# A change to a kernel

A Trainium2 kernel in raw Bass. Each change is traced through the code before it is run; then its result is given, and at the end why.

## The inputs

From the reference program:

~~~python
D_MODEL = 1024
BATCH = 1
SEQ = 512
DEPTH = 2
N_MEM = 256
EPS = 1e-6
MLA_HEADS = 8
MLA_Q_RANK = 384
MLA_KV_RANK = 256
MLA_NOPE = 64
MLA_ROPE = 32
MLA_V = 64
ROPE_BASE = 10000.0
Q_BLOCK = 128
HG_HEADS = 4
HG_KEY = 128
HG_VAL = 128
HG_CHUNK = 64
HG_KW = HG_HEADS * HG_KEY
HG_VW = HG_HEADS * HG_VAL
GM_GROUPS = 4
GM_GROUP_CH = 128
GM_CHUNK = 128
GM_WIDTH = GM_GROUPS * GM_GROUP_CH
X_HEADS = 4
X_HEAD_DIM = D_MODEL // X_HEADS
D_FF = -(-8 * D_MODEL // (3 * 256)) * 256
IN_SIZES = (MLA_Q_RANK, MLA_KV_RANK, MLA_ROPE,
            HG_KW, HG_KW, HG_VW, HG_VW,
            2 * GM_WIDTH,
            3 * D_MODEL)
IN_WIDTH = sum(IN_SIZES)
kernel_name = "hybrid_mla_hgrn2_gmlp_block"
_drawn_inputs = setup_inputs
def setup_inputs(seed: int = 0) -> dict:
    key = jax.random.key(seed)
    ks = iter(jax.random.split(key, 40))
    f32 = jnp.float32
    def w(shape, fan_in):
        return jax.random.normal(next(ks), shape, f32) * fan_in ** -0.5
    def gain(shape):
        return 1.0 + 0.05 * jax.random.normal(next(ks), shape, f32)
    L = DEPTH
    x = jax.random.normal(next(ks), (BATCH, SEQ, D_MODEL), f32)
    mem = jax.random.normal(next(ks), (BATCH, N_MEM, D_MODEL), f32)
    offset = jax.random.randint(next(ks), (BATCH, 1), 0, 1024, dtype=jnp.int32)
    positions = offset + jnp.arange(SEQ, dtype=jnp.int32)[None, :]
    return {
        "x": x, "mem": mem, "positions": positions,
        "mix_norm": gain((L, D_MODEL)),
        "w_in": w((L, D_MODEL, IN_WIDTH), D_MODEL),
        "mla_q_norm": gain((L, MLA_Q_RANK)),
        "mla_w_uq": w((L, MLA_Q_RANK, MLA_HEADS * (MLA_NOPE + MLA_ROPE)), MLA_Q_RANK),
        "mla_kv_norm": gain((L, MLA_KV_RANK)),
        "mla_w_ukv": w((L, MLA_KV_RANK, MLA_HEADS * (MLA_NOPE + MLA_V)), MLA_KV_RANK),
        "hg_lower_bounds": 0.5 * jax.random.normal(next(ks), (L, HG_KW), f32),
        "hg_head_norm": gain((L, HG_VAL)),
        "gm_ln_g": gain((L, GM_WIDTH)),
        "gm_ln_b": 0.02 * jax.random.normal(next(ks), (L, GM_WIDTH), f32),
        "gm_w_s": w((L, GM_GROUPS, GM_CHUNK, GM_CHUNK), GM_CHUNK),
        "gm_b_s": 1.0 + 0.02 * jax.random.normal(next(ks), (L, GM_GROUPS, GM_CHUNK), f32),
        "w_branch_a": w((L, MLA_HEADS * MLA_V, D_MODEL), MLA_HEADS * MLA_V),
        "w_branch_b": w((L, HG_VW, D_MODEL), HG_VW),
        "w_branch_c": w((L, GM_WIDTH, D_MODEL), GM_WIDTH),
        "w_mix_out": w((L, D_MODEL, D_MODEL), D_MODEL),
        "xa_norm": gain((L, D_MODEL)),
        "mem_norm": gain((L, D_MODEL)),
        "xa_w_q": w((L, D_MODEL, D_MODEL), D_MODEL),
        "xa_w_kv": w((L, D_MODEL, 2 * D_MODEL), D_MODEL),
        "xa_w_o": w((L, D_MODEL, D_MODEL), D_MODEL),
        "ffn_norm": gain((L, D_MODEL)),
        "ffn_w_in": w((L, D_MODEL, 2 * D_FF), D_MODEL),
        "ffn_w_out": w((L, D_FF, D_MODEL), D_FF),
        "final_norm": gain((D_MODEL,)),
    }
def setup_inputs(seed=0):
    import zlib
    import numpy as np
    out = dict(_drawn_inputs(seed))
    spreads = {}
    factors = {'mla_q_norm': 8.0,
     'mla_kv_norm': 6.441,
     'hg_lower_bounds': 12.187,
     'gm_ln_g': 3.35,
     'gm_ln_b': 8.0,
     'gm_b_s': 6.175,
     'xa_norm': 8.0,
     'mem_norm': 5.479}
    for name, (base, spread) in spreads.items():
        noise = np.random.default_rng([zlib.crc32(name.encode()), seed]).standard_normal(out[name].shape)
        drawn = base * np.exp(spread * noise) if base else spread * noise
        out[name] = __import__('jax').numpy.asarray(drawn.astype(out[name].dtype))
    for name, factor in factors.items():
        out[name] = (out[name] * factor).astype(out[name].dtype)
    return out
~~~

## The kernel

This version passes the check below. Parts that the changes do not touch are left out, as marked.

~~~python
from contextlib import ExitStack
import numpy as np
import concourse.bass as bass
from concourse import mybir
F32 = mybir.dt.float32
F32R = mybir.dt.float32r
BF16 = mybir.dt.bfloat16
I32 = mybir.dt.int32
ALU = mybir.AluOpType
ACT = mybir.ActivationFunctionType
AX = mybir.AxisListType
P = 128
DM, T, L, NM = 1024, 512, 2, 256
EPS = 1e-6
KT = DM // P
TT = T // P
QR, KVR, NOPE, ROPE, VD, HA = 384, 256, 64, 32, 64, 8
HG, CH = 4, 32
NCH = T // CH
XH, XD = 4, 256
FF = 2816
FT = FF // P
O_CQ, O_CKV = 0, QR
O_KR = O_CKV + KVR
O_HQ = O_KR + ROPE
O_HF, O_HI, O_HG = O_HQ + 512, O_HQ + 1024, O_HQ + 1536
O_GU = O_HQ + 2048
O_GV = O_GU + 512
O_GATE = O_GV + 512
NEG = -1e30
VECS = [("mix_norm", 8, L), ("final_norm", 8, 1), ("xa_norm", 8, L), ("mem_norm", 8, L), ("ffn_norm", 8, L), ("mla_q_norm", 3, L),
        ("mla_kv_norm", 2, L), ("hg_head_norm", 1, L), ("gm_ln_g", 4, L), ("gm_ln_b", 4, L),
        ("hg_lower_bounds", 4, L)]
VROW, VCUR, VN = {}, {}, {}
# ... lines 35 to 38 left out
    _c += _k
VROWS, VCOLS = _r, _c
LEVELS = [16, 8, 4, 2, 1]
NL = len(LEVELS)
CUM, SUF = NL, NL + 1
C_ID, C_TRI, C_IDB, C_NEGB, C_SEG = 0, P, 2 * P, 5 * P // 2, 3 * P
C_MASK = C_SEG
C_FREQ = C_MASK + (NL + 1) * CH
CCOLS = C_FREQ + 2
TABLES = 4
def constants():
    c = np.zeros((P, CCOLS), np.float32)
    i = np.arange(P)
    c[:, C_ID:C_ID + P] = np.eye(P)
    half = ROPE // 2
    c[:, C_TRI:C_TRI + P] = i[:, None] <= i[None, :]
    for c0, v in ((C_IDB, np.eye(P)), (C_NEGB, np.where(i[None, :] > i[:, None], NEG, 0.0))):
        halves = (v.astype(np.float32).view(np.uint32) >> 16).astype(np.uint16)
        c[:, c0:c0 + P // 2] = halves.view(np.float32)
    ms, mt = i[:, None] % CH, np.arange(CH)[None, :]
    for n, h in enumerate(LEVELS):
        c[:, C_MASK + n * CH:C_MASK + (n + 1) * CH] = (ms // (2 * h) == mt // (2 * h)) & ((ms // h) % 2 == 0) & ((mt // h) % 2 == 1)
    c[:, C_MASK + NL * CH:C_MASK + (NL + 1) * CH] = ms == mt
    freq = (10000.0 ** (-np.arange(0, ROPE, 2) / ROPE)).astype(np.float32)
    c[:, C_FREQ] = freq[i % half]
    c[:, C_FREQ + 1] = np.where(i % ROPE < half, -1.0, 1.0)
    return c
PART_OF = [(3,), (0, 1), (2,)]
PARTS = 3 * HA // 4
def part(s):
    return s // 3, PART_OF[s % 3]
def key_blocks(blocks):
    return [(kb, [i for i in blocks if i >= kb]) for kb in range(max(blocks) + 1)]
def plan():
    u = lambda name, j=0: ("u", name, j)
    p = [("sqs_last",), u("gv", 0), u("gv", 1), ("lb",), u("gv", 2), u("gv", 3), ("norm", "mix"), u("hf", 0), ("f_0", 0), ("spread",), ("angle", 0), ("gm_mean",), ("gm_ws",)]
    p += [u("gu", 0), ("f_1", 0), ("gm_var",), u("gu", 1), ("gm_sum",), ("f_2", 0), u("gu", 2), ("f_3", 0), u("gu", 3), ("hg_b", 0), ("gm_mix",), u("hq", 0)]
    p += [("angle", 1), u("hg", 0), ("hg_m", 0), ("hg_q", 0), u("hi", 0), u("hi", 1), u("hi", 2), ("sin",), u("hi", 3)]
    for h in range(HG):
        n = h + 1
        more = n < HG
        nxt = [u("hf", n), u("hq", n), u("hg", n)] if more else [u("cq", 0), u("cq", 1), u("cq", 2)]
        p += [u("gate_c", 2 * h)] + ([("hg_out", h - 1), ("hg_q", h), u("y_c", 2 * h), ("hg_rs", h - 1), nxt[0]] if h else [u("y_c", 2 * h), nxt[0]])
        p += [("hg_attn", h, 0)] + ([("f_0", n)] if more else []) + [u("gate_c", 2 * h + 1), ("hg_attn", h, 1)]
        p += ([("f_1", n)] if more else []) + [nxt[1]] + ([("hg_norm", h - 1)] if h else []) + [("hg_state", h)] + ([("f_2", n)] if more else [])
        p += [u("y_c", 2 * h + 1)] + ([("hg_ob", h - 1)] if h else []) + ([("f_3", n), ("hg_b", n)] if more else [])
        p += [nxt[2], ("hg_m", n)] if more else [nxt[2], u("gate_b", 0), ("hg_out", h)]
    p += [("cq_split",), u("ckv", 0), ("norm_q",), ("hg_rs", HG - 1), u("ckv", 1), u("kr"), u("qr"), ("norm_kv",), ("hg_norm", HG - 1)]
    p += [("kr_rot",), u("qn", 0), ("rkv",), ("q_rot", 0), ("hg_ob", HG - 1), ("q_rot", 1), u("kn"), u("v"), u("qn", 1), u("gate_b", 1)]
    f = [x for h in range(8) for x in (u("y_b", h), u("gate_b", h + 2) if h < 6 else u("gate_a", h - 6))]
    for s in range(PARTS):
# ... lines 90 to 104 left out
PLAN = plan()
READERS_PLAN = list(PLAN)
# ... lines 107 to 109 left out
UNITS = [s[1:] for s in PLAN if s[0] == "u"]
UNIT_AT = {s: n for n, s in enumerate(UNITS)}
NU = len(UNITS)
FO_KT = [8, 8, 6]
GATES = [u for u in UNITS if u[0][:5] == "gate_"]
GATE_AT = {u: i for i, u in enumerate(GATES)}
Y_OF = [("y_" + u[0][-1], u[1]) for u in GATES]
NS, NR = 4, 3
LEFT_OUT = UNIT_AT[("y_b", 3)]
PLACE = [n + (n >= LEFT_OUT) for n in range(NU)]
assert (NU + 1) % NS == 0 and (NU + 1) % NR == 0
def user(place):
    return place - (place >= LEFT_OUT)
def freed(n):
    places = [PLACE[n] + NS] + ([PLACE[n] + 1 + NS] if PLACE[n] + 1 == LEFT_OUT else [])
    return [user(q) for q in places if q != LEFT_OUT and user(q) < NU]
TOKEN_MAJOR = ("gv", "hi")
PRODUCTS = {"qn": 2, "qr": 2, "kn": 4, "v": TT}
TRANSFERS = {"qn": QR // P, "qr": QR // P, "kn": KVR // P, "v": KVR // P}
def last_of(name, j):
    return ("u", name, j * PRODUCTS[name] + PRODUCTS[name] - 1) if name in PRODUCTS else ("u", name, j)
# ... lines 131 to 146 left out
def build(nc, a, out, known):
# ... lines 148 to 151 left out
    with ExitStack() as ctx:
        sems = {}
        def sem(name):
            if name not in sems:
                sems[name] = ctx.enter_context(nc.semaphore(name))
            return sems[name]
        for e in ("tensor", "vector", "scalar", "gpsimd"):
            sem(e + "_done")
        def did(engine, *step):
            count[engine] = count.get(engine, 0) + 1
            counted["mark"][step] = (engine, phase[0], count[engine])
            return sem(engine + "_done"), 1
        def after(l, *step):
            engine, of, n = mark.get(step, ("tensor", "before", 1))
            s = sem(engine + "_done")
            if of == "before":
                return s, n
            b, t = base.get(engine, 1), total.get(engine, 1)
            if of == "after":
                return s, b + L * t + n
            if phase[0] == "after":
                return s, b + (L - 1) * t + n
            return s, l * t + (b + n)
        def own(l, engine):
            n = count.get(engine, 0)
            s = sem(engine + "_done")
            if phase[0] == "before":
                return s, n
            b, t = base.get(engine, 1), total.get(engine, 1)
            return (s, l * t + (b + n)) if phase[0] == "layer" else (s, b + L * t + n)
        def before(l, *step):
            engine, _, n = mark.get(step, ("tensor", "before", 1))
            b, t = base.get(engine, 1), total.get(engine, 1)
            return sem(engine + "_done"), l * t + max(b + n - t, 1)
        def earlier(l, engine):
            b, t = base.get(engine, 1), total.get(engine, 1)
            return sem(engine + "_done"), l * t + b
        def starts(engine):
            phase[0] = "before"
            count[engine] = 0
        def layers(engine):
            counted["base"][engine] = count[engine]
            phase[0] = "layer"
            count[engine] = 0
        def ends(engine):
            counted["total"][engine] = count[engine]
            phase[0] = "after"
            count[engine] = 0
        TILE = 2048
        start = (nc.sbuf_base + 31) // 32 * 32
        def at(name, tile, shape, dt=F32):
            return nc.alloc_sbuf_tensor_at(name, shape, dt, offset=start + int(tile * TILE))
# ... lines 204 to 208 left out
        wL = at("wL", 38, [P, NS, 1024], F32R)
        mask = at("mask", 48, [P, NL + 1, CH])
        cosT = at("cosT", 49.75, [P, T])
        sinT = at("sinT", 50.75, [P, T])
# ... lines 213 to 228 left out
        B0 = 53.625
        acc = at("acc", B0, [P, 8, T])
        RA, RB, RC = B0 + 8, B0 + 16, B0 + 24
        gate = at("gate", RC, [P, 2, T])
        ytmp = at("ytmp", RC + 2, [P, T])
        sqs = at("sqs", RC + 3, [P, T])
        sq = at("sq", RC + 4, [P, 2, T])
        rstd = at("rstd", RC + 6, [P, T])
        csq = at("csq", RC + 4, [P, T])
        rkv = at("rkv", RC + 5, [P, T])
        spare = at("spare", RC + 7, [P, T])
        W = RC + 8
        rh = at("rh", W + 24.75, [P, T])
        gv = at("gv", B0, [P, TT, T])
        gu = at("gu", B0 + 4, [P, 4, T])
        gwT = at("gwT", RB + 4, [P, 4, P])
        gsum = at("gsum", RB + 5, [P, T])
        gws = at("gws", RB + 6, [P, 4, P])
        gbs = at("gbs", RB + 7, [P, 4, P])
        gcH = at("gcH", RA, [P, 4, T], F32R)
        gcL = at("gcL", RA + 4, [P, 4, T], F32R)
        hkq = at("hkq", W, [P, 2, 2, T])
        hk, hq = hkq[:, :, 0, :], hkq[:, :, 1, :]
        hsg = at("hsg", W + 4, [P, 2, T])
        hvt = [at("hvt" + str(i), place, [P, HG * P]) for i, place in enumerate((W + 6, W + 7, RC + 6, RC + 7))]
        gsums = at("gsums", 47, [P, T])
        restart = at("restart", 48.375, [P, T])
        t0 = at("t0", W + 11, [P, T])
        t1 = at("t1", W + 12, [P, T])
        t2 = at("t2", W + 13, [P, T])
        t3 = at("t3", W + 14, [P, T])
        dec = [at("dec" + str(i), place, [P, T]) for i, place in enumerate((W + 15, W + 16, W + 17, 46, W + 8, W + 9, W + 10))]
        st = at("st", W + 18, [P, NCH, P])
        suft = at("suft", RC + 4, [P, TT, P])
        attn = at("attn", 49.375, [P, 2, 2, CH])
        mprod = at("mprod", W + 23, [P, 2, NL + 1, CH])
        onrm = at("onrm", W + 22, [P, T])
        qcum = at("qcum", W + 23.75, [P, 2, 2, P])
        obH = at("obH", RB, [P, 4, T], F32R)
        obL = at("obL", RB + 4, [P, 4, T], F32R)
        cq = [at("cq" + str(k), W + place, [P, T]) for k, place in enumerate((0, 1, 4))]
        cqH = at("cqH", W + 6, [P, 3, T], F32R)
        cqL = at("cqL", W + 9, [P, 3, T], F32R)
        ckH = at("ckH", W + 12, [P, 2, T], F32R)
        ckL = at("ckL", W + 14, [P, 2, T], F32R)
        mv = at("mv", W, [P, TT, HA * VD])
        qr = at("qr", W + 4, [P, 2, T])
        qn = at("qn", W + 16, [P, 4, T])
        kn = at("kn", W + 20, [P, 4, T])
        qt = at("qt", W + 20, [P, 2, T])
        mp = at("mp", W + 6, [P, 2, 4, T])
        mpt = at("mpt", RC + 4, [P, 4, T])
        ssm = at("ssm", 48, [P, 2, 4, 8])
        ckv = at("ckv", W + 18, [P, 2, T])
        krt = at("krt", W + 23, [P, T])
        kro = sqs
        fm = at("fm", RC + 4, [P, 2, T])
        oaH = at("oaH", RA, [P, 4, T], F32R)
        oaL = at("oaL", RA + 4, [P, 4, T], F32R)
        mgH = at("mgH", RB, [P, 8, T], F32R)
        mgL = at("mgL", W, [P, 8, T], F32R)
        mt = at("mt", W + 16, [P, 2, DM])
        mH = at("mH", W + 8, [P, KT, NM], F32R)
        mL = at("mL", W + 12, [P, KT, NM], F32R)
# ... lines 293 to 298 left out
        xqH = at("xqH", RA, [P, KT, T], F32R)
        xqL = at("xqL", RC, [P, KT, T], F32R)
        xoH = at("xoH", W, [P, KT, T], F32R)
        xoL = at("xoL", RA, [P, KT, T], F32R)
# ... lines 303 to 313 left out
        PS = ctx.enter_context(nc.psum_tensor("PS", [P, 8, 512], F32))
        def bank(*step):
            return PS[:, bank_of.get(step, 0), :]
        def heads_of(t, s):
            quad, blocks = part(s)
            return t[:, 2 * quad:2 * quad + 2, blocks[0] * P:(blocks[-1] + 1) * P]
        def col(name, j=0):
            return cur[:, VCUR[name] + j:VCUR[name] + j + 1]
        block = ctx.enter_context(nc.Block())
        def low_done(l, n):
            return sem("weights_low"), l * NU + (n + 1 + NR)
        def source(l, name, j):
            def cols(w, lo, n, k0=0, kt=None):
                rows_ = w.shape[1] if kt is None else kt * P
                return w[bass.ds(l, 1), k0:k0 + rows_, lo:lo + n].rearrange("o (k p) n -> p (o k) n", p=P)
# ... lines 329 to 354 left out
        def quarter(n):
            c = slice(n * DM // 4, (n + 1) * DM // 4)
            return xin[:, :, c], a["x"][0].rearrange("(i p) d -> p i d", p=P)[:, :, c]
        def stored(i, c0, c1):
            return out[0, i * P:(i + 1) * P, c0:c1], otok[:, i, c0:c1]
        def transfers(n):
            return TRANSFERS.get(UNITS[n][0], 1)
        def weights_of(n, t, slots, b=0):
            kt, m = shape_of(*UNITS[n])
            t = t[:, PLACE[n] % slots, :]
            if UNITS[n][0] in ("qn", "kn"):
                t = t[:, 0:kt * m]
                return t.rearrange("p (f e b c) -> p b f e c" if slots == NR else "p (f b e c) -> p b f e c", e=2, b=2, c=NOPE)[:, b]
            if UNITS[n][0] != "kr":
                return t[:, 0:kt * m]
            if slots == NR:
                return t[:, 0:KT * ROPE].rearrange("p (k o c) -> p k o c", o=1, c=ROPE).broadcast_to([P, KT, 4, ROPE])
            return t[:, 0:kt * m].rearrange("p (k g c) -> p k g c", g=4, c=ROPE)
# ... lines 373 to 415 left out
        def raw_in(l, n):
            s = PLACE[n] % NR
            same = [q for q in range(NU) if PLACE[q] % NR == s]
            return sem(f"raw_in{s}"), l * 16 * sum(map(transfers, same)) + 16 * sum(transfers(q) for q in same if q <= n)
        @block.gpsimd
        def _(pool):
            starts("gpsimd")
            nc.gpsimd.memset(ones[:], 1.0).then_inc(*did("gpsimd", "ones_set"))
            layers("gpsimd")
            ends("gpsimd")
        @block.tensor
        def _(pe):
# ... lines 428 to 430 left out
            def take(l, step, reader, keep=False, held=None):
                b = 7 if keep else turn[0] % 7
                turn[0] += not keep
                if fresh[b]:
                    pe.wait_ge(*before(l, *last_reader.get(b, ("x0", 0))))
                elif readers[b] and held is not None:
                    held.append(readers[b])
                elif readers[b]:
                    pe.wait_ge(*after(l, *readers[b]))
                fresh[b] = False
                readers[b] = reader
                counted["bank"][step] = b
                return PS[:, b, :]
            def last_of_each(l, held):
                for e in ("scalar", "vector"):
                    steps = [x for x in held if mark.get(x, ("",))[0] == e]
                    if steps:
                        pe.wait_ge(*after(l, *max(steps, key=lambda x: mark[x][2])))
            def busy(n):
                for _ in range(n):
                    nc.tensor.matmul(PS[:, 7, 0:P], ones[:], ones[:], start=True, stop=True)
# ... lines 452 to 470 left out
            BEGUN = {"xo": KT // 2, "y_a": 2}
            def unit(l, name, j, begin=False):
# ... lines 473 to 478 left out
                else:
                    pe.wait_ge(*low_done(l, n))
                def product(o, xh, xl, first=True, last=True, key=None, k0=0, ks=None):
                    for k in ks or range(kts):
                        if key:
                            pe.wait_ge(*after(l, *key(k)))
                        w0, w1 = wH[:, s, k * m:(k + 1) * m], wL[:, s, k * m:(k + 1) * m]
                        nc.tensor.matmul(o, w0, xh(k0 + k), start=(first and k == 0), stop=False)
                        nc.tensor.matmul(o, w0, xl(k0 + k), start=False, stop=False)
                        ins = nc.tensor.matmul(o, w1, xh(k0 + k), start=False, stop=(last and k == kts - 1))
                    return ins
                def in_two(xh, xl, key):
                    if begin:
                        return product(take(l, me, ("ev", name, j)), xh, xl, key=key, ks=range(BEGUN[name]))
                    return product(PS[:, counted["bank"][me], :], xh, xl, key=key, ks=range(BEGUN[name], kts))
# ... lines 494 to 585 left out
            with pe.Fori(0, L) as l:
                readers[:] = [None] * 8
                fresh[:] = [True] * 8
                turn[0] = 2
                for step in PLAN:
# ... lines 591 to 593 left out
                    elif kind == "begin":
                        unit(l, step[1], step[2], begin=True)
                    elif step == ("norm", "mix"):
                        o = take(l, ("nrm", "mix"), ("std", "mix"))
                        pe.wait_ge(*after(l, "sqs", "mix"))
                        for i in range(TT):
                            ins = nc.tensor.matmul(o[:, i:i + 1], sqs[:, i * P:(i + 1) * P], ones[:, 0:1], start=True, stop=True)
                        ins.then_inc(*did("tensor", "nrm", "mix"))
                    elif kind == "spread":
                        o = take(l, ("spread",), ("rh", "mix"))
                        pe.wait_ge(*after(l, "rstd", "mix"))
                        for i in range(TT):
                            ins = nc.tensor.matmul(o[:, i * P:(i + 1) * P], rmt[:, i:i + 1].broadcast_to([P, P]), ident[:], start=True, stop=True)
                        ins.then_inc(*did("tensor", "spread"))
                    elif kind == "norm":
                        which = step[1]
                        o = take(l, ("nrm", which), ("std", which))
                        pe.wait_ge(*after(l, "sqs", which))
                        nc.tensor.matmul(o, ones[:], sqs[:], start=True, stop=True).then_inc(*did("tensor", "nrm", which))
                    elif kind == "gm_ws":
                        o = take(l, ("gm_ws",), ("gwT", 3))
# ... lines 615 to 618 left out
                    elif kind == "gm_sum":
                        o = take(l, ("gm_sum",), ("gb", 3))
                        pe.wait_ge(*after(l, "gwT", 3))
                        nc.tensor.matmul(o, ones[:], gwT[:].rearrange("p g t -> p (g t)"), start=True, stop=True).then_inc(*did("tensor", "gm_sum"))
                    elif kind == "gm_mix":
                        for g in range(4):
                            o = take(l, ("gm_mix", g), ("gm_b", g))
                            if g == 0:
                                pe.wait_ge(*after(l, "gm_n", TT - 1))
                            for i in range(TT):
                                ins = nc.tensor.matmul(o[:, i * P:(i + 1) * P], gv[:, i, g * P:(g + 1) * P], gwT[:, g, :], start=True, stop=True)
                            ins.then_inc(*did("tensor", "gm_mix", g))
                    elif kind == "hg_attn":
                        h, half = step[1:]
                        o = take(l, ("hg_suft", h, half), ("suft", h, half))
                        if half == 0:
                            pe.wait_ge(*after(l, "dec_k", h))
                        for i in range(2):
                            ins = nc.tensor.transpose(o[:, i * P:(i + 1) * P], dec[SUF][:, (2 * half + i) * P:(2 * half + i + 1) * P], ident[:])
                        ins.then_inc(*did("tensor", "hg_suft", h, half))
                        if half == 0:
                            pe.wait_ge(*after(l, "dec_l", h, NL - 1))
                        o = take(l, ("hg_attn", h, half), ("attn_m", h, half))
                        for i in range(2):
                            for n in range(NL + 1):
                                for c in range(4):
                                    tok = slice(half * T // 2 + (4 * i + c) * CH, half * T // 2 + (4 * i + c + 1) * CH)
                                    k_ = dec[n][:, tok] if n < NL - 1 else hk[:, h % 2, tok]
                                    q_ = dec[n][:, tok] if n < NL else hq[:, h % 2, tok]
                                    col0 = (i * (NL + 1) + n) * CH
                                    ins = nc.tensor.matmul(o[c * CH:(c + 1) * CH, col0:col0 + CH], k_, q_, start=True, stop=True)
                        ins.then_inc(*did("tensor", "hg_attn", h, half))
                    elif kind == "hg_state":
                        h = step[1]
                        held = [("suft", h, 1)]
                        o = [take(l, ("hg_state", h, q), ("st", h), held=held) for q in range(4)]
                        last_of_each(l, held)
                        for c in range(NCH):
                            i, q = c // 4, slice((c % 4) * CH, (c % 4 + 1) * CH)
                            ins = nc.tensor.matmul(o[c % 4][:, i * P:(i + 1) * P], suft[q, i, :], hvt[i][q, h * P:(h + 1) * P], start=True, stop=True)
                        ins.then_inc(*did("tensor", "hg_state", h))
                    elif kind == "hg_out":
                        h = step[1]
                        ob_bank = take(l, ("hg_out", h), ("o_n", h), keep=True)
                        ready = [("st", h), ("attn", h, 1), ("dec_all", h)]
                        pe.wait_ge(*after(l, *max(ready, key=lambda x: mark.get(x, (0, 0, 0))[2])))
                        for cc in range(1, NCH):
                            i, r = cc // 4, slice(cc % 4 * CH, (cc % 4 + 1) * CH)
                            nc.tensor.matmul(ob_bank[r, i * P:(i + 1) * P], qcum[:, i // 2, i % 2, r], st[:, cc, :],
                                             start=(i == 0 or cc == 4), stop=False, skip_group_check=True)
                        for i in range(TT):
                            for c in range(4):
                                r = slice(c * CH, (c + 1) * CH)
                                ins = nc.tensor.matmul(ob_bank[r, i * P:(i + 1) * P], attn[r, i // 2, i % 2, :], hvt[i][r, h * P:(h + 1) * P],
                                                       start=False, stop=True, skip_group_check=True)
                        ins.then_inc(*did("tensor", "hg_out", h))
                    elif kind == "hg_norm":
# ... lines 676 to 681 left out
                    elif kind == "norm_q":
                        o = take(l, (kind,), (kind + "_std",))
                        pe.wait_ge(*after(l, kind + "_sum"))
                        nc.tensor.matmul(o, ones[:], sqs[:], start=True, stop=True).then_inc(*did("tensor", kind))
                    elif kind == "norm_kv":
                        o = take(l, ("rkt",), ("rkt_std",))
                        pe.wait_ge(*after(l, "norm_kv_sum"))
                        for i in range(TT):
                            ins = nc.tensor.matmul(o[:, i:i + 1], ytmp[:, i * P:(i + 1) * P], ones[:, 0:1], start=True, stop=True)
                        ins.then_inc(*did("tensor", "rkt"))
                    elif kind == "rkv":
                        o = take(l, ("rkv",), ("rkv",))
                        pe.wait_ge(*after(l, "rkt_r"))
                        for i in range(TT):
                            ins = nc.tensor.matmul(o[:, i * P:(i + 1) * P], rkt[:, i:i + 1].broadcast_to([P, P]), ident[:], start=True, stop=True)
                        ins.then_inc(*did("tensor", "rkv_b"))
                    elif kind == "mla_s":
# ... lines 699 to 703 left out
                        o = {}
                        for c, i in enumerate(blocks):
                            n = (i + 1) * P
                            for hh in (0, 2, 1, 3):
                                if c == 0:
                                    o[hh] = take(l, ("mla_s", s, hh), ("p", s, hh))
                                r, pair = slice((hh // 2) * NOPE, (hh // 2 + 1) * NOPE), 2 * quad + hh % 2
                                nc.tensor.matmul(o[hh][:, c * P:c * P + n], qn[r, pair, i * P:n], kn[r, pair, 0:n], start=(c == 0), stop=False, skip_group_check=True)
                        for c, i in enumerate(blocks):
                            n = (i + 1) * P
                            for hh in range(4):
                                r = slice(hh * ROPE, (hh + 1) * ROPE)
                                nc.tensor.matmul(o[hh][:, c * P:c * P + n], qr[r, quad, i * P:n], kro[r, 0:n], start=False, stop=False, skip_group_check=True)
                        for hh in range(4):
                            for c, i in enumerate(blocks):
# ... lines 719 to 834 left out
        def _(act):
# ... lines 836 to 841 left out
            def high(l, which, j, gain_):
                nc.scalar.activation(hH[:, j, :], xT[:, j, :], ACT.Copy, scale=gain_).then_inc(*did("scalar", "h_hi", which, j))
            def square_of(l, which, j):
                nc.scalar.activation(sqs[:] if j == 0 else sq[:, j % 2, :], xT[:, j, :], ACT.Square)\
                    .then_inc(*did("scalar", "sq", which, j))
            def x_in(kt):
                act.wait_ge(*after(None, "x_t", kt))
                nc.scalar.activation(xT[:, kt, :], bank("x_t", kt), ACT.Copy).then_inc(*did("scalar", "x0", kt))
            def high_in(kt):
                act.wait_ge(*after(None, "x0", kt))
                if kt == 0:
                    act.wait_ge(*after(None, "vecs"))
                high(None, "start", kt, vecs[:, VROW["mix_norm"] + kt:VROW["mix_norm"] + kt + 1])
# ... lines 855 to 860 left out
            def split(l, n):
                act.wait_ge(*raw_in(l, n))
                if PLACE[n] >= NS:
                    nm, j = UNITS[user(PLACE[n] - NS)]
                    act.wait_ge(*after(l, *last_of(nm, j)))
                else:
                    act.wait_ge(*before(l, "u", *UNITS[user(PLACE[n] - NS + NU + 1)]))
                if UNITS[n][0] in ("qn", "kn"):
                    nc.scalar.activation(weights_of(n, wH, NS, 1), weights_of(n, raw, NR, 1), ACT.Copy)
                nc.scalar.activation(weights_of(n, wH, NS), weights_of(n, raw, NR), ACT.Copy).then_inc(*did("scalar", "hi", n))
            def residual(l, j, which, last_unit):
                act.wait_ge(*after(l, "ev", last_unit, j))
                if which != "mix" or j < 2:
                    high(l, which, j, col({"mix": "mix_norm", "xa": "xa_norm", "ffn": "ffn_norm"}[which], j))
                if j >= 3:
                    act.wait_ge(*after(l, "sqs", which, j - 2))
                square_of(l, which, j)
            def root(l, which):
                act.wait_ge(*after(l, "nrm", which))
                nc.scalar.activation(rh[:], bank("nrm", which), ACT.Sqrt, scale=1.0 / DM, bias=EPS).then_inc(*did("scalar", "std", which))
            with act.Fori(0, L) as l:
# ... lines 882 to 895 left out
                split(l, 3)
                act.dma_start(gws[:], a["gm_w_s"][bass.ds(l, 1)].rearrange("o g t s -> t (o g) s")).then_inc(sem("gws_in"), 16)
                act.dma_start(gbs[:].rearrange("p g t -> p (g t)"),
                              a["gm_b_s"].rearrange("l g t -> l (g t)")[bass.ds(l, 1), :].broadcast_to([P, T]))\
                    .then_inc(sem("gbs_in"), 16)
                act.dma_start(mask[:].rearrange("p n t -> p (n t)"), a["consts"][:, C_MASK:C_MASK + (NL + 1) * CH]).then_inc(sem("mask_in"), 16)
                act.dma_start(pos[:], a["positions"].broadcast_to([P, T])).then_inc(sem("pos_in"), 16)
                for k in range(KT):
# ... lines 904 to 906 left out
                for step in READERS_PLAN:
                    kind = step[0]
                    if kind == "u":
# ... lines 910 to 917 left out
                        elif name in TOKEN_MAJOR:
                            if j == 3:
                                for i in range(TT):
# ... lines 921 to 926 left out
                                    else:
                                        nc.scalar.activation(hvt[i][:], bank("hi", i), ACT.Copy, scale=rmt[:, i:i + 1]).then_inc(*did("scalar", "hi_ev", i))
                        elif name in ("hq", "hg"):
                            act.wait_ge(*after(l, "sc", name, j))
# ... lines 931 to 1007 left out
                    elif kind == "f_2":
                        h = step[1]
                        nc.scalar.preload_act_table_set("natural_log_exp_and_others")
                        act.wait_ge(*after(l, "f_sp", h))
                        nc.scalar.activation(hk[:, h % 2, :], t3[:], ACT.Exp, scale=-1.0).then_inc(*did("scalar", "k_exp", h))
                        act.wait_ge(*after(l, "f_t", h))
                        nc.scalar.activation(t0[:], t2[:], ACT.Abs, bias=lbc[:, 3, h:h + 1]).then_inc(*did("scalar", "d_abs", h))
# ... lines 1015 to 1029 left out
                    elif kind == "hg_b":
                        h = step[1]
                        for n in (SUF, 0, 1, 2, 3):
                            act.wait_ge(*after(l, "sums", h, n))
                            nc.scalar.activation(dec[n][:], dec[n][:], ACT.Exp).then_inc(*did("scalar", "dec", h, n))
                        for n, src in ((NL - 1, t0), (CUM, gsums)):
                            nc.scalar.activation(dec[n][:], src[:], ACT.Exp).then_inc(*did("scalar", "dec", h, n))
                    elif kind == "hg_attn":
                        h, half = step[1:]
# ... lines 1039 to 1059 left out
                    elif kind == "cq_split":
                        act.wait_ge(*after(l, "hg_out", HG - 1))
                        for k in range(QR // P):
                            nc.scalar.activation(cqH[:, k, :], cq[k][:], ACT.Copy, scale=col("mla_q_norm", k)).then_inc(*did("scalar", "cq_hi", k))
# ... lines 1064 to 1095 left out
                    elif kind == "mla_v":
# ... lines 1097 to 1100 left out
                        if s == PARTS - 1:
                            act.dma_start(mt[:], a["mem"][0].rearrange("(i p) d -> p i d", p=P)).then_inc(sem("mem_in"), 16)
                    elif kind == "mem_1":
                        for i in range(2):
# ... lines 1105 to 1162 left out
        def _(dve):
            starts("vector")
            V = nc.vector
# ... lines 1166 to 1170 left out
            def low_x(l, which, j, hi, gain_):
                dve.wait_ge(*after(l, "h_hi", hi, j))
                V.scalar_tensor_tensor(out=hL[:, j, :], in0=xT[:, j, :], scalar=gain_, in1=hH[:, j, :].bitcast(F32),
                                       op0=ALU.mult, op1=ALU.subtract)\
                    .then_inc(*((sem("mix_h_ready"), 1) if which == "mix" else did("vector", "h_lo", which, j)))
            def add_square(l, which, j, sq_of, last=False):
                if j < 1:
                    return
                dve.wait_ge(*after(l, "sq", sq_of, j))
                dve.wait_ge(*own(l, "vector"))
                V.tensor_tensor(sqs[:], sqs[:], sq[:, j % 2, :], ALU.add).then_inc(
                    *(did("vector", "sqs", which) if last else did("vector", "sqs", which, j)))
            def x_in(kt):
                dve.wait_ge(*after(None, "x_t", kt))
                V.tensor_copy(xT[:, kt, :], bank("x_t", kt)).then_inc(*did("vector", "x0", kt))
            def low_in(kt):
                low_x(None, "mix", kt, "start", vecs[:, VROW["mix_norm"] + kt:VROW["mix_norm"] + kt + 1])
# ... lines 1188 to 1193 left out
            def residual(l, name, j, which, step):
                dve.wait_ge(*after(l, *step))
                V.tensor_tensor(xT[:, j, :], xT[:, j, :], bank(*step) if name != "fo" else bank("fo", j), ALU.add)\
                    .then_inc(*did("vector", "ev", name, j))
                g = {"mix": "mix_norm", "xa": "xa_norm", "ffn": "ffn_norm"}[which]
                for k in ([j - 1] if j and name != "fo" else []) + ([KT - 1] if j == KT - 1 and which != "mix" else []):
                    low_x(l, which, k, which, col(g, k))
                    add_square(l, which, k, which, last=(k == KT - 1))
            def normed(l, me, dst, src, scale):
                V.tensor_tensor(dst, src, scale, ALU.mult).then_inc(*did("vector", *me))
            def low(l, dst, src, hi, waits, *step):
                dve.wait_ge(*after(l, *waits))
                V.tensor_tensor(dst, src, hi.bitcast(F32), ALU.subtract).then_inc(*did("vector", *step))
# ... lines 1207 to 1226 left out
            def weight_low(l, n):
                dve.wait_ge(*after(l, "hi", n))
                if UNITS[n][0] in ("qn", "kn"):
                    V.tensor_tensor(weights_of(n, wL, NS, 1), weights_of(n, raw, NR, 1), weights_of(n, wH, NS, 1).bitcast(F32), ALU.subtract)
                V.tensor_tensor(weights_of(n, wL, NS), weights_of(n, raw, NR), weights_of(n, wH, NS).bitcast(F32), ALU.subtract)\
                    .then_inc(sem("weights_low"), 1)
            with dve.Fori(0, L) as l:
# ... lines 1234 to 1248 left out
                for step in READERS_PLAN:
# ... lines 1250 to 1257 left out
                    elif kind == "lb":
                        R = VROW["hg_lower_bounds"]
# ... lines 1260 to 1305 left out
                        dve.wait_ge(*own(l, "vector"))
                        V.tensor_copy(lbc[:], lbv[:, :, bass.ds(l * 4, 4)]).then_inc(*did("vector", "lbc"))
                    elif kind == "angle":
                        if step[1] == 0:
# ... lines 1310 to 1336 left out
                    elif kind == "gm_sum":
                        V.memset(restart[:], 1.0).then_inc(*did("vector", "restart_1"))
                        dve.wait_ge(*own(l, "vector"))
                        V.memset(restart[:].rearrange("p (c t) -> p c t", t=CH)[:, :, 0:1], 0.0).then_inc(*did("vector", "restart"))
                        dve.wait_ge(*after(l, "gm_sum"))
                        dve.wait_ge(sem("gbs_in"), l * 16 + 16)
# ... lines 1343 to 1366 left out
                    elif kind == "f_3":
                        h = step[1]
                        dve.wait_ge(*after(l, "k_exp", h))
                        V.tensor_scalar(hk[:, h % 2, :], hk[:, h % 2, :], lbc[:, 0, h:h + 1], None, ALU.mult).then_inc(*did("vector", "hk", h))
                        dve.wait_ge(*after(l, "d_ln", h))
                        V.scalar_tensor_tensor(out=t0[:], in0=t2[:], scalar=lbc[:, 2, h:h + 1], in1=t1[:], op0=ALU.max, op1=ALU.add)\
                            .then_inc(*did("vector", "lf", h))
                    elif kind == "hg_b":
                        h = step[1]
                        chunks = lambda t: t[:].rearrange("p (c t) -> p c t", t=CH)
                        if h:
                            dve.wait_ge(*after(l, "dec", h - 1, CUM))
                        dve.wait_ge(*own(l, "vector"))
                        V.tensor_tensor_scan(gsums[:], restart[:], t0[:], 0.0, ALU.mult, ALU.add).then_inc(*did("vector", "gsums", h))
                        dve.wait_ge(*own(l, "vector"))
                        V.tensor_tensor(chunks(dec[SUF]), chunks(gsums)[:, :, CH - 1:CH].broadcast_to([P, NCH, CH]), chunks(gsums), ALU.subtract)\
                            .then_inc(*did("vector", "sums", h, SUF))
                        for n, w in enumerate(LEVELS[:-1]):
                            d, g = (x[:].rearrange("p (b two w) -> p b two w", two=2, w=w) for x in (dec[n], gsums))
                            middle = g[:, :, 0, w - 1:w].broadcast_to([P, T // (2 * w), w])
                            V.tensor_tensor(d[:, :, 0, :], middle, g[:, :, 0, :], ALU.subtract).then_inc(*did("vector", "sums_0", h, n))
                            V.tensor_tensor(d[:, :, 1, :], g[:, :, 1, :], middle, ALU.subtract).then_inc(*did("vector", "sums", h, n))
                    elif kind == "hg_m":
                        h = step[1]
                        q_, k_ = (t[:, h % 2, :] for t in (hq, hk))
                        dve.wait_ge(*after(l, "dec", h, SUF))
                        dve.wait_ge(*own(l, "vector"))
                        V.tensor_tensor(dec[SUF][:], dec[SUF][:], k_, ALU.mult).then_inc(*did("vector", "dec_k", h))
                        if h == 0:
                            dve.wait_ge(*after(l, "ev", "hq", h))
                        for n, w in enumerate(LEVELS[:-1]):
                            dve.wait_ge(*after(l, "dec", h, n))
                            d = dec[n][:].rearrange("p (b two w) -> p b two w", two=2, w=w)
                            kq = bass.AP(hkq, (h % 2) * 2 * T, [[4 * T, P], [2 * w, T // (2 * w)], [T + w, 2], [1, w]])
                            V.tensor_tensor(d, d, kq, ALU.mult).then_inc(*did("vector", "dec_l", h, n))
                        dve.wait_ge(*after(l, "dec", h, CUM))
                        V.tensor_tensor(dec[NL - 1][:], dec[NL - 1][:], q_, ALU.mult).then_inc(*did("vector", "dec_l", h, NL - 1))
                        V.tensor_copy(eb[:].rearrange("p a c -> p (a c)"), dec[CUM][:].rearrange("p (c t) -> p c t", t=CH)[:, :, CH - 1]).then_inc(*did("vector", "eb", h))
                    elif kind == "hg_q":
                        h = step[1]
                        q_ = hq[:, h % 2, :]
                        if h:
                            dve.wait_ge(*after(l, "hg_out", h - 1))
                        dve.wait_ge(*own(l, "vector"))
                        V.tensor_tensor(qcum[:].rearrange("p a i t -> p (a i t)"), dec[CUM][:], q_, ALU.mult).then_inc(*did("vector", "dec_all", h))
                    elif kind == "hg_attn":
                        h, half = step[1:]
                        if h:
                            dve.wait_ge(*after(l, "hg_out", h - 1))
                        elif half == 0:
                            dve.wait_ge(sem("mask_in"), l * 16 + 16)
                        dve.wait_ge(*after(l, "hg_attn", h, half))
                        dve.wait_ge(*own(l, "vector"))
                        V.tensor_tensor(mprod[:].rearrange("p i n t -> p i (n t)"), mask[:].rearrange("p (o n) t -> p o (n t)", o=1).broadcast_to([P, 2, (NL + 1) * CH]),
                                        bank("hg_attn", h, half)[:, 0:2 * (NL + 1) * CH].rearrange("p (i x) -> p i x", i=2), ALU.mult)\
                            .then_inc(*did("vector", "attn_m", h, half))
                        dve.wait_ge(*own(l, "vector"))
# ... lines 1424 to 1443 left out
                    elif kind == "hg_norm":
                        h = step[1]
                        dve.wait_ge(*after(l, "hg_norm", h))
                        dve.wait_ge(*after(l, "ev", "hg", h))
                        V.scalar_tensor_tensor(out=onrm[:], in0=bank("hg_norm", h), scalar=col("hg_head_norm"), in1=hsg[:, h % 2, :],
                                               op0=ALU.mult, op1=ALU.mult).then_inc(*did("vector", "o_t", h))
                    elif kind == "hg_ob":
# ... lines 1451 to 1476 left out
                    elif kind == "mem_1":
# ... lines 1478 to 1480 left out
                        for i in range(2):
                            V.tensor_scalar(mt[:, i, :], mt[:, i, :], mst[:, 2 + i:3 + i], None, ALU.mult).then_inc(*did("vector", "mem_hat", i))
                    elif kind == "mem":
                        for k in range(KT):
# ... lines 1485 to 1662 left out
def kernel(**inputs):
# ... lines 1664 to 1669 left out
    for _ in range(3):
        nc = bacc.Bacc("TRN2", target_bir_lowering=False, num_devices=1, dynamic_dma_scratch_size=1024)
        a = {name: nc.dram_tensor("in_" + name, v.shape, mybir.dt.from_np(v.dtype), kind="ExternalInput").ap()
             for name, v in arrays.items()}
        out = nc.dram_tensor("out", (1, T, DM), F32, kind="ExternalOutput").ap()
# ... lines 1675 to 1678 left out
~~~

## The check

Each version is built for the chip and then run in the instruction-level simulator with its race detector on. The run must end, and the outputs must be finite and agree with the reference within bounds. A version can fail by a data race, a semaphore race, a deadlock, NaN or inf, wrong values, a read of memory that it has not written, or a refusal by the build. The simulator fills memory that was never written with NaN and refuses most reads of bytes that still belong to an earlier tile.

## Change 1, to the kernel above

~~~diff
--- before.py
+++ after.py
@@ -57,8 +57,9 @@
         c[:, c0:c0 + P // 2] = halves.view(np.float32)
     ms, mt = i[:, None] % CH, np.arange(CH)[None, :]
     for n, h in enumerate(LEVELS):
+        n += h == 1
         c[:, C_MASK + n * CH:C_MASK + (n + 1) * CH] = (ms // (2 * h) == mt // (2 * h)) & ((ms // h) % 2 == 0) & ((mt // h) % 2 == 1)
-    c[:, C_MASK + NL * CH:C_MASK + (NL + 1) * CH] = ms == mt
+    c[:, C_MASK + (NL - 1) * CH:C_MASK + NL * CH] = ms == mt
     freq = (10000.0 ** (-np.arange(0, ROPE, 2) / ROPE)).astype(np.float32)
     c[:, C_FREQ] = freq[i % half]
     c[:, C_FREQ + 1] = np.where(i % ROPE < half, -1.0, 1.0)
@@ -249,6 +250,7 @@
         gcL = at("gcL", RA + 4, [P, 4, T], F32R)
         hkq = at("hkq", W, [P, 2, 2, T])
         hk, hq = hkq[:, :, 0, :], hkq[:, :, 1, :]
+        head = at("head", W, [P, 9, T])
         hsg = at("hsg", W + 4, [P, 2, T])
         hvt = [at("hvt" + str(i), place, [P, HG * P]) for i, place in enumerate((W + 6, W + 7, RC + 6, RC + 7))]
         gsums = at("gsums", 47, [P, T])
@@ -640,13 +642,15 @@
                             pe.wait_ge(*after(l, "dec_l", h, NL - 1))
                         o = take(l, ("hg_attn", h, half), ("attn_m", h, half))
                         for i in range(2):
-                            for n in range(NL + 1):
+                            for n in range(NL):
                                 for c in range(4):
                                     tok = slice(half * T // 2 + (4 * i + c) * CH, half * T // 2 + (4 * i + c + 1) * CH)
+                                    own_q = 1 + 2 * (h % 2)
                                     k_ = dec[n][:, tok] if n < NL - 1 else hk[:, h % 2, tok]
-                                    q_ = dec[n][:, tok] if n < NL else hq[:, h % 2, tok]
+                                    q_ = dec[n][:, tok] if n < NL - 1 else head[:, own_q:9:8 - own_q, tok]
                                     col0 = (i * (NL + 1) + n) * CH
-                                    ins = nc.tensor.matmul(o[c * CH:(c + 1) * CH, col0:col0 + CH], k_, q_, start=True, stop=True)
+                                    cols = CH if n < NL - 1 else 2 * CH
+                                    ins = nc.tensor.matmul(o[c * CH:(c + 1) * CH, col0:col0 + cols], k_, q_, start=True, stop=True)
                         ins.then_inc(*did("tensor", "hg_attn", h, half))
                     elif kind == "hg_state":
                         h = step[1]
~~~

### Trace

1. The hunks, in order.
   - `constants()`: the level-1 mask moves from column block 4 to block 5, and the identity mask from block 5 to block 4.
   - Allocations: a new name `head` at W, [P, 9, T] F32.
   - Tensor `hg_attn`: the n loop has 5 trips instead of 6. The last trip takes a two-row moving operand from `head` and writes 64 columns. Bank, waits and increment lines are unchanged.

2. Masks. `LEVELS` is [16, 8, 4, 2, 1]. For n=0..3, `h == 1` is false, so blocks 0..3 keep their masks. At n=4, h=1, `n += h == 1` gives 5, and the slice is `C_MASK + 160 : C_MASK + 192`. The following line fills `C_MASK + 128 : C_MASK + 160` with `ms == mt`. Six blocks are filled, none twice, and `C_FREQ` still starts at `C_MASK + 192`. The `mask` DMA copies all 192 columns. The expected layout is therefore the diagonal in block 4 and level 1 in block 5.

3. Does `head` name the right bytes? One T row of F32 is 512*4 = 2048 bytes, one tile. `hkq` at W is [P, 2, 2, T], so hk of parity 0 is W, hq of parity 0 is W+1, hk of parity 1 is W+2, hq of parity 1 is W+3. `own_q = 1 + 2 * (h % 2)` gives 1 or 3, which is hq. The `dec` places are W+15, W+16, W+17, 46, W+8, W+9, W+10, so dec[4], that is dec[NL-1], is W+8 and equals head[8].

4. The slice `own_q:9:8 - own_q`. For h=0 and 2 it is 1:9:7, naming 1 and 8. For h=1 and 3 it is 3:9:5, naming 3 and 8 (13 is past the stop). Two rows each time, hq first and dec[4] second. `head` spans W to W+9, below `rh` at W+24.75, so the address range is already in use and no space is added.

5. Are the products the old ones? Formerly n=4 used `hk` with dec[4] and n=5 used `hk` with `hq`. Now n=4 keeps `hk` stationary and streams hq[tok], then dec[4][tok], 32 columns each. Block 4 receives k·q and block 5 receives k·dec[4]. Step 2 put the diagonal mask on block 4 and level 1 on block 5, so the pairing agrees. The lines that sum `mprod` over n are partly left out; a sum over all blocks does not depend on their order.

6. Output columns. i=0, n=4: col0=128, to 192. i=1, n=4: col0=(6+4)*32=320, to 384. With n=0..3 covering 0..128 and 192..320, all 384 columns read by `bank("hg_attn", h, half)[:, 0:2 * (NL + 1) * CH]` are written. The width of 64 fits one bank. Each matmul has `start=True` and its own columns, so a `has_written` clear over the bank and quadrant drops no data, as the Trainium skill's PSUM page says.

7. Operand legality. The moving operand is [128, 2, 32] F32: partitions step by one row in dim 0, and the later step is 7*512=3584 or 5*512=2560 elements inside the partition, below 32768. The SBUF page's rule that partitions come from dim 0 alone is met. The output is a flat 64 columns against 2x32 moving elements, equal in count. The matmul's handling of this shape pair in the builder is not printed; the counts match.

8. Who orders the reads? dec[4] is multiplied in `hg_m` under `did("vector", "dec_l", h, NL - 1)`, and `pe.wait_ge(*after(l, "dec_l", h, NL - 1))` stands before the first matmul of half 0; half 1 follows on the same queue. hq for the same `tok` was read in the old n=5 trip by the same engine under the same waits. The rows between, such as `hsg` at W+4 and `hvt` at W+6, are skipped by the stride, so ScalarE writes there do not overlap the elements read.

9. Completion. 40 matmuls per half replace 48. `ins` is still the last one (i=1, n=4, c=3), and carries `did("tensor", "hg_attn", h, half)`. Matmuls complete in program order per the tensor engine page, so later overwrites of hq and dec[4] see the same release. Semaphore counts do not change.

10. Weighing. Masks, columns and addresses agree for both parities, and no wait moved. The riskiest access is `head[:, own_q:9:8 - own_q, tok]`; the `dec_l` wait of NL-1 closes its dec[4] half. A residual doubt is the builder's acceptance of the stepped slice and the 3-D moving operand. The forecast is a pass.

Verdict before the run: it passes the check (chance of passing: 88 in 100).

### Result

The version read memory that it had not written, or went out of bounds.

~~~text
RuntimeError: Attempt to read data for sbuf tensor head_91 (id: 48) accessed memory that's potentially conflicting with
  - hkq_90 (line 204, 
~~~

## Trying a fix

The message says that a read through `head_91` reached bytes that may conflict with `hkq_90`; the text is cut there, so further owners may be missing. Change 1 allocates `head` at W without writing through it. The hq rows at W+1 and W+3 are written as `hkq`, and row 8, at W+8, as `dec[4]`. The `hg_attn` operand `head[:, own_q:9:8 - own_q, tok]` therefore reads bytes owned by other tensors: equal addresses do not carry ownership. One operand needs one owner for both rows. Making hk, hq and `dec[NL - 1]` views of `head` supplies it. The stride also spans `hsg` and `hvt[0:2]`, at W+4 to W+7; they become views too, in case the refusal goes by range. `hg_m` then needs partition step 9*T, not 4*T.

~~~diff
--- before.py
+++ after.py
@@ -249,9 +249,9 @@
         gcH = at("gcH", RA, [P, 4, T], F32R)
         gcL = at("gcL", RA + 4, [P, 4, T], F32R)
-        hkq = at("hkq", W, [P, 2, 2, T])
+        head = at("head", W, [P, 9, T])
+        hkq = head[:, 0:4, :].rearrange("p (b two) t -> p b two t", two=2)
         hk, hq = hkq[:, :, 0, :], hkq[:, :, 1, :]
-        head = at("head", W, [P, 9, T])
-        hsg = at("hsg", W + 4, [P, 2, T])
-        hvt = [at("hvt" + str(i), place, [P, HG * P]) for i, place in enumerate((W + 6, W + 7, RC + 6, RC + 7))]
+        hsg = head[:, 4:6, :]
+        hvt = [head[:, 6, :], head[:, 7, :]] + [at("hvt" + str(i), place, [P, HG * P]) for i, place in ((2, RC + 6), (3, RC + 7))]
         gsums = at("gsums", 47, [P, T])
         restart = at("restart", 48.375, [P, T])
@@ -260,5 +260,5 @@
         t2 = at("t2", W + 13, [P, T])
         t3 = at("t3", W + 14, [P, T])
-        dec = [at("dec" + str(i), place, [P, T]) for i, place in enumerate((W + 15, W + 16, W + 17, 46, W + 8, W + 9, W + 10))]
+        dec = [head[:, 8, :] if i == NL - 1 else at("dec" + str(i), place, [P, T]) for i, place in enumerate((W + 15, W + 16, W + 17, 46, W + 8, W + 9, W + 10))]
         st = at("st", W + 18, [P, NCH, P])
         suft = at("suft", RC + 4, [P, TT, P])
@@ -1402,5 +1402,5 @@
                             dve.wait_ge(*after(l, "dec", h, n))
                             d = dec[n][:].rearrange("p (b two w) -> p b two w", two=2, w=w)
-                            kq = bass.AP(hkq, (h % 2) * 2 * T, [[4 * T, P], [2 * w, T // (2 * w)], [T + w, 2], [1, w]])
+                            kq = bass.AP(head, (h % 2) * 2 * T, [[9 * T, P], [2 * w, T // (2 * w)], [T + w, 2], [1, w]])
                             V.tensor_tensor(d, d, kq, ALU.mult).then_inc(*did("vector", "dec_l", h, n))
                         dve.wait_ge(*after(l, "dec", h, CUM))
~~~

Producers and the two-row matmul now name `head`, while every row keeps its old address, so no space total, wait or count changes. `hkq` stays a four-dimensional view, and only its printed hand-built pattern needs the handle. Left-out lines could still need a handle where a view now stands. A check that treats the stepped operand as one range could also report writes to the skipped rows. Both look less likely than a pass. Chance of passing: 80 in 100.

The patched version passed the check.

The run confirms that naming `head` as the owner passes the check; it was not run on a chip. Every row keeps its place and no wait moves, so the program accesses the same bytes in the same order and only the check is quieted. Nothing of the change is given up. No run tested the `hsg` and `hvt` views alone, so their need is unproven. The lines that write hq are left out; that they write through `hq` is likely.

## Why change 1 failed

The deciding rule comes from the check's text: most reads of bytes that still belong to an earlier tile are refused. Before the change `hq` and `dec[4]` were each read under their own allocation. The SBUF page describes an operand as a start address and step/count pairs, with no tensor name. The same waits order the same bytes, so only the checker objects as far as these lines show; a chip was not run.

The trace in hindsight. Step 3 is true of the addresses, but it settled "Does `head` name the right bytes?" by address alone. Step 4 then counted "the address range is already in use" as a space matter, and step 8 accepted the hq read because the old n=5 trip read it "under the same waits". Ownership by name was never tested.

The diff shows it. `head` occurs in two places, the `at("head", W, [P, 9, T])` line and the `q_` operand, and neither writes.

Step 10, whose forecast of a pass is the false step, named the right access, but closed only its `dec[4]` half, and that with a wait, which orders time and does not change ownership. Its remaining doubt, the stepped slice and the 3-D moving operand, was aimed elsewhere: the patched version keeps both and passes. The recounted numbers hold: 40 against 48 matmuls, strides 3584 and 2560, columns 128 to 192 and 320 to 384.

To carry over. When a change adds a second allocation over live SBUF bytes and reads them through it, look for the line that writes those bytes under the new name; matching addresses and waits do not satisfy this check's ownership rule.
